# A change to a kernel

A Trainium2 kernel in Tile for eight cores. Each change is traced through the code before it is run; then its result is given, and at the end why.

## The inputs

From the reference program:

~~~python
D_MODEL = 2048
BATCH = 1
SEQ = 512
DEPTH = 1
N_META = 16
CHUNK = 128
PAD = CHUNK - N_META
A_HEADS = 8
A_DK = 64
A_DV = 2 * A_DK
Q_W = A_HEADS * 2 * A_DK
V_W = A_HEADS * A_DV
D_SSM = D_MODEL
S_HEADDIM = 64
S_HEADS = D_SSM // S_HEADDIM
S_GROUPS = 4
S_HPG = S_HEADS // S_GROUPS
S_STATE = 128
S_CONV = 4
CONV_DIM = D_SSM + 2 * S_GROUPS * S_STATE
SPLIT_SIZES = [Q_W, Q_W, V_W, V_W, D_SSM, CONV_DIM, S_HEADS, D_MODEL, D_MODEL]
P_IN = sum(SPLIT_SIZES)
SPLIT_IDX = [int(v) for v in np.cumsum(SPLIT_SIZES)[:-1]]
EPS = 1e-6
NEG = -1e30
kernel_name = 'hybrid_diffattn_ssd_gated_merge'
_first_inputs = setup_float32
_narrow_inputs = setup_float32
~~~

The reference program's inputs, by name, type and shape, before any split over the cores:

~~~text
x: bfloat16 [1, 512, 2048]
meta: bfloat16 [16, 2048]
norm_g: bfloat16 [1, 2048]
w_in: bfloat16 [1, 2048, 13344]
conv_w: bfloat16 [1, 4, 3072]
conv_b: bfloat16 [1, 3072]
dt_bias: bfloat16 [1, 32]
a_log: bfloat16 [1, 32]
d_skip: bfloat16 [1, 32]
ssm_norm_g: bfloat16 [1, 2048]
lam_q1: bfloat16 [1, 64]
lam_k1: bfloat16 [1, 64]
lam_q2: bfloat16 [1, 64]
lam_k2: bfloat16 [1, 64]
subln_g: bfloat16 [1, 128]
w_br_attn: bfloat16 [1, 1024, 2048]
w_br_ssm: bfloat16 [1, 2048, 2048]
w_out: bfloat16 [1, 2048, 2048]
final_g: bfloat16 [2048]
~~~

## The kernel

This version passes the check below.

~~~python
import math
import ml_dtypes
import numpy as np
import concourse.bass as bass
import concourse.tile as tile
from concourse import mybir
F32 = mybir.dt.float32
BF = mybir.dt.bfloat16
ACT = mybir.ActivationFunctionType
ALU = mybir.AluOpType
AX = mybir.AxisListType
D = 2048
KT = 16
NT = 4
M = 16
S = 512
L = S + M
EPS = 1e-6
GROUP = [list(range(8))]
CORES = ("core_a", "core_b", "hbm")
O_Q, O_K, O_V, O_G, O_Z = 0, 1024, 2048, 3072, 4096
O_XS, O_B, O_C, O_DT = 6144, 8192, 8704, 9216
O_MA, O_MS = 9248, 11296
def input_shard_spec():
    return {
        "w_br_attn": (None, None, CORES),
        "w_br_ssm": (None, None, CORES),
        "w_out": (None, None, CORES),
        "final_g": (CORES,),
        "ssm_norm_g": (None, CORES),
        "dt_bias": (None, CORES),
        "a_log": (None, CORES),
        "d_skip": (None, CORES),
    }
def _tables():
    i = np.arange(128)
    ident = np.eye(128, dtype=np.float32)
    tri_le = (i[:, None] <= i[None, :]).astype(np.float32)
    tri_gt = (i[:, None] > i[None, :]).astype(np.float32)
    neg = np.where(i[None, :] > i[:, None], np.float32(-1e30), np.float32(0))
    ones = np.ones((128, 128), np.float32)
    mm = np.zeros((128, 128), np.float32)
    mm[:M] = 1.0
    consts = np.concatenate([ident, tri_le, tri_gt, neg, ones, mm], axis=1).astype(ml_dtypes.bfloat16)
    j = np.arange(L)
    alibi = np.zeros((8, 2, L), np.float32)
    for h in range(8):
        s = 2.0 ** (-(h + 1))
        alibi[h, 0] = s * 128 * (j // 128)
        alibi[h, 1] = s * (j % 128)
    return consts, alibi.reshape(8, 2 * L).astype(ml_dtypes.bfloat16)
def kernel(tc, ins, outs):
    nc = tc.nc
    V, A, G, T, SY = nc.vector, nc.scalar, nc.gpsimd, nc.tensor, nc.sync
    consts_np, alibi_np = _tables()
    consts_d = nc.inline_tensor(consts_np, name="consts_tab")
    alibi_d = nc.inline_tensor(alibi_np, name="alibi_tab")
    pid = nc.partition_id()
    grp = pid // 2
    par = pid % 2
    x, w_in = ins["x"], ins["w_in"]
    out = outs[0]
    from contextlib import ExitStack
    with ExitStack() as es:
        cp = es.enter_context(tc.tile_pool(name="cp", bufs=1))
        wp = es.enter_context(tc.tile_pool(name="wp", bufs=2))
        pp = es.enter_context(tc.tile_pool(name="pp", bufs=2, space=bass.MemoryType.PSUM))
        pt = es.enter_context(tc.tile_pool(name="pt", bufs=2, space=bass.MemoryType.PSUM))
        ps = es.enter_context(tc.tile_pool(name="ps", bufs=2, space=bass.MemoryType.PSUM))
        pm = es.enter_context(tc.tile_pool(name="pm", bufs=1, space=bass.MemoryType.PSUM))
        py_ = es.enter_context(tc.tile_pool(name="py", bufs=1, space=bass.MemoryType.PSUM))
        kT = [cp.tile([128, L], BF, name=f"kT{m}") for m in range(2)]
        for m in range(2):
            G.memset(kT[m][64 * (1 - m):64 * (1 - m) + 64, :], 0.0)
        xall = cp.tile([128, NT, D], BF, name="xall")
        xt = [xall[:, t, :] for t in range(NT)]
        xflat = xall[:].rearrange("p t d -> p (t d)")
        xm_ = cp.tile([128, D], BF, name="xm", tag="w_ba")
        xm = xm_[0:M, :]
        identt = cp.tile([128, 128], BF, name="identt")
        ident = identt[:]
        con = cp.tile([128, 640], BF, name="con")
        tri_le, tri_gt = con[:, 0:128], con[:, 128:256]
        neg, ones, mmask = con[:, 256:384], con[:, 384:512], con[:, 512:513]
        rows = cp.tile([19, 128], BF, name="rows")
        rcv = cp.tile([5, 384], BF, name="rcv")
        cw, cb_ = ins["conv_w"], ins["conv_b"]
        xo = pid * 256
        bco = grp * 128 + par * 512
        def xload(t):
            SY.dma_start(out=xt[t], in_=x[0, t * 128:(t + 1) * 128, :])
        def wsrc(off, n, k0=0, k1=KT):
            return w_in[0, k0 * 128:k1 * 128, bass.ds(off, n)].rearrange("(k p) c -> p k c", p=128)
        def wload(t_, off, n, k0=0, k1=KT):
            SY.dma_start(out=t_[:, k0:k1, :], in_=wsrc(off, n, k0, k1))
        w_xs = cp.tile([128, KT, 256], BF, name="w_xs", tag="w_xs")
        w_bc = cp.tile([128, KT, 128], BF, name="w_bc")
        w_vd = cp.tile([128, KT, 132], BF, name="w_vd")
        w_kqz = cp.tile([128, 8448], BF, name="w_kqz")
        w_k = w_kqz[:, 0:2048].rearrange("p (k c) -> p k c", c=128)
        w_q = w_kqz[:, 2048:4096].rearrange("p (k c) -> p k c", c=128)
        w_z = w_kqz[:, 4096:8192].rearrange("p (k c) -> p k c", c=256)
        w_g = cp.tile([128, KT, 128], BF, name="w_g")
        w_m = cp.tile([128, KT, 512], BF, name="w_m", tag="w_m")
        dtb = cp.tile([128, 4], BF, name="dtb")
        alog = cp.tile([128, 4], BF, name="alog")
        dsk = cp.tile([128, 2], BF, name="dsk")
        lamv = cp.tile([128, 4, 64], BF, name="lamv")
        fg = cp.tile([128, 256], BF, name="fg")
        SY.dma_start(out=ident, in_=consts_d[:, 0:128])
        A.dma_start(out=rows[0:16, :], in_=ins["norm_g"][0, :].rearrange("(k c) -> k c", c=128))
        for h_ in range(2):
            SY.dma_start(out=xall[:, 0, h_ * 1024:(h_ + 1) * 1024], in_=x[0, 0:128, h_ * 1024:(h_ + 1) * 1024])
        xload(1)
        wload(w_xs, xo + O_XS, 256, 0, 8)
        wload(w_xs, xo + O_XS, 256, 8, 16)
        xload(2)
        A.dma_start(out=xm, in_=ins["meta"][:, :])
        xload(3)
        SY.dma_start(out=rcv[0:4, 0:256], in_=cw[0, :, bass.ds(xo, 256)])
        SY.dma_start(out=rcv[4:5, 0:256], in_=cb_[0:1, bass.ds(xo, 256)])
        SY.dma_start(out=rcv[0:4, 256:384], in_=cw[0, :, bass.ds(bco + 2048, 128)])
        SY.dma_start(out=rcv[4:5, 256:384], in_=cb_[0:1, bass.ds(bco + 2048, 128)])
        wload(w_bc, bco + O_B, 128)
        for m in range(2):
            o = 64 * (1 - m)
            SY.dma_start(out=kT[m][o:o + 2, :], in_=alibi_d[bass.ds(pid, 1), :].rearrange("o (a l) -> (o a) l", a=2))
        wload(w_k, pid * 128 + O_K, 128)
        wload(w_q, pid * 128 + O_Q, 128)
        A.dma_start(out=con[:], in_=consts_d[:, 128:768])
        SY.dma_start(out=w_vd[:, :, 0:128], in_=wsrc(pid * 128 + O_V, 128))
        SY.dma_start(out=w_vd[:, :, 128:132], in_=wsrc(pid * 4 + O_DT, 4))
        wload(w_g, pid * 128 + O_G, 128)
        SY.dma_start(out=dtb[:], in_=ins["dt_bias"][0:1, :].to_broadcast([128, 4]))
        SY.dma_start(out=alog[:], in_=ins["a_log"][0:1, :].to_broadcast([128, 4]))
        SY.dma_start(out=rows[16:18, :], in_=ins["ssm_norm_g"][0, :].rearrange("(k c) -> k c", c=128))
        SY.dma_start(out=rows[18:19, :], in_=ins["subln_g"][0:1, :])
        for i, n in enumerate(["lam_q1", "lam_q2", "lam_k1", "lam_k2"]):
            SY.dma_start(out=lamv[:, i, :], in_=ins[n][0:1, :].to_broadcast([128, 64]))
        for t in range(2):
            for hh in range(2):
                SY.dma_start(out=dsk[64 * hh:64 * hh + 64, t:t + 1], in_=ins["d_skip"][0:1, 2 * t + hh:2 * t + hh + 1].to_broadcast([64, 1]))
        gated = []
        def gdma(out, in_):
            gated.append(SY.dma_start(out=out, in_=in_))
        gdma(w_z, wsrc(pid * 256 + O_Z, 256))
        for i in range(0, KT, 8):
            gdma(out=w_m[:, i:i + 8, 0:256], in_=wsrc(pid * 256 + O_MA, 256, i, i + 8))
            gdma(out=w_m[:, i:i + 8, 256:512], in_=wsrc(pid * 256 + O_MS, 256, i, i + 8))
        w_o = cp.tile([128, 16, 256], BF, name="w_o")
        gdma(out=w_o[:], in_=ins["w_out"][0].rearrange("(k p) c -> p k c", p=128))
        gdma(out=fg[:], in_=ins["final_g"][:].unsqueeze(0).to_broadcast([128, 256]))
        xres = cp.tile([128, NT, 256], BF, name="xres")
        gdma(out=xres[:], in_=x[0, :, bass.ds(xo, 256)].rearrange("(t p) c -> p t c", p=128))
        w_ba = cp.tile([128, 8, 256], BF, name="w_ba", tag="w_ba")
        gdma(out=w_ba[:], in_=ins["w_br_attn"][0].rearrange("(k p) c -> p k c", p=128))
        w_bs = cp.tile([128, 16, 256], BF, name="w_bs", tag="w_xs")
        gdma(out=w_bs[:], in_=ins["w_br_ssm"][0].rearrange("(k p) c -> p k c", p=128))
        ssq = cp.tile([128, 5, 2], F32, name="ssq")
        G.memset(ssq[:], 0.0)
        epst = cp.tile([128, 1], F32, name="epst")
        G.memset(epst[:], EPS)
        nhalf = cp.tile([128, 16], F32, name="nhalf")
        G.memset(nhalf[:], -0.5)
        qT = [cp.tile([128, S], BF, name=f"qT{m}") for m in range(2)]
        raw = [cp.tile([128, 3 + L], BF, name=f"raw{i}") for i in range(3)]
        xdt = [cp.tile([128, 4, 128], BF, name=f"xdt{c}") for c in range(NT)]
        prb = [cp.tile([128, 4, 128], BF, name=f"prb{c}") for c in range(NT)]
        yg_all = [cp.tile([128, 8, 258], BF, name=f"yga{t}") for t in range(NT)]
        yg_mine = cp.tile([128, NT, 258], BF, name="yg_mine")
        oa_all = [cp.tile([128, 8, 128], BF, name=f"oaa{t}") for t in range(NT)]
        oa_mine = cp.tile([128, NT, 128], BF, name="oa_mine")
        bc_all = cp.tile([128, 8, L], BF, name="bc_all")
        bct = cp.tile([128, 2, L], BF, name="bct")
        mg_all = [xflat[:, 2048 * t:2048 * t + 2048].rearrange("p (r c f) -> p r c f", r=8, c=2) for t in range(NT)]
        mg_mine = cp.tile([128, NT, 2, 128], BF, name="mg_mine")
        f_all = [yg_all[t][:, :, 0:257] for t in range(NT)]
        f_mine = cp.tile([128, NT, 257], BF, name="f_mine")
        with tc.manual_schedule(engines={mybir.EngineType.PE, mybir.EngineType.Pool}):
            uT = cp.tile([128, KT, L], BF, name="uT", tag="uT")
            cols = cp.tile([128, 40], F32, name="cols")
            gcol = cols[:, 0:16]
            rstd = cp.tile([128, 5], F32, name="rstd")
            ms = cp.tile([128, 5], F32, name="ms")
            def sumsq(t, xa, P_):
                ja = cp.tile([128, D // 2], BF, name="ja", tag="junk")
                A.activation(ja[0:P_], xa[:, 0:1024], ACT.Square, scale=D ** -0.5, accum_out=ssq[0:P_, t, 0:1])
                jv = cp.tile([128, D // 2], BF, name="jv", tag="junkv")
                V.scalar_tensor_tensor(jv[0:P_], xa[:, 1024:], 1.0 / D, xa[:, 1024:], ALU.mult, ALU.mult, accum_out=ssq[0:P_, t, 1:2])
            def xtrans(t):
                o = M + t * 128
                for ka, kb, pool, tag in ((0, 5, pt, "pt"), (5, 11, ps, "ps"), (11, 16, pt, "pt")):
                    n = kb - ka
                    tp = pool.tile([128, n, 128], BF, name="tp", tag=tag)
                    for k in range(ka, kb):
                        T.transpose(tp[:, k - ka, :], xt[t][:, k * 128:(k + 1) * 128], ident)
                    if tag == "pt":
                        V.tensor_tensor(uT[:, ka:kb, o:o + 128], tp[:], gcol[:, ka:kb].unsqueeze(2).to_broadcast([128, n, 128]), ALU.mult)
                    else:
                        for k in range(ka, kb):
                            A.activation(uT[:, k, o:o + 128], tp[:, k - ka, :], ACT.Copy, scale=gcol[:, k:k + 1])
            pr = pm.tile([128, 64], BF, name="pr", tag="pm")
            T.transpose(pr[:, 0:16], rows[0:16, :], ident[0:16, 0:16])
            V.tensor_copy(cols[:, 0:16], pr[:, 0:16])
            for t in range(2):
                xtrans(t)
                sumsq(t, xt[t], 128)
            def mmrange(p, w, c0, a, b):
                for k in range(KT):
                    T.matmul(p[:, a:b], lhsT=w[:, k, c0:c0 + 128], rhs=uT[:, k, M + a:M + b], start=k == 0, stop=k == KT - 1)
            def mmmeta(p2, w, c0):
                for k in range(KT):
                    T.matmul(p2[:, 0:M], lhsT=w[:, k, c0:c0 + 128], rhs=uT[:, k, 0:M], start=k == 0, stop=k == KT - 1)
            pxs = [pp.tile([128, S], F32, name="p", tag="pp") for _ in range(2)]
            for i in range(2):
                mmrange(pxs[i], w_xs, i * 128, 0, 256)
                xtrans(2 + i)
                sumsq(2 + i, xt[2 + i], 128)
            tpm = pt.tile([128, 16, M], BF, name="tpm", tag="pt")
            for k in range(KT):
                T.transpose(tpm[:, k, :], xm[:, k * 128:(k + 1) * 128], ident[0:M, 0:M])
            V.tensor_tensor(uT[:, :, 0:M], tpm[:], gcol.unsqueeze(2).to_broadcast([128, 16, M]), ALU.mult)
            sumsq(4, xm, M)
            V.tensor_tensor(ms[:], ssq[:, :, 0], ssq[:, :, 1], ALU.add)
            A.activation(ms[:], ms[:], ACT.Sqrt, bias=epst[:])
            V.reciprocal(rstd[:], ms[:])
            dg = cp.tile([128, 5, 128], F32, name="dg", tag="junk")
            for t in range(5):
                V.tensor_scalar(dg[:, t, :], ident, rstd[:, t:t + 1], None, ALU.mult)
            onesf = cp.tile([128, 128], F32, name="onesf", tag="junkv")
            G.memset(onesf[:], 1.0)
            rsh = cp.tile([128, 5], F32, name="rsh")
            V.tensor_scalar_mul(rsh[:], rstd[:], 0.5)
            prc = pm.tile([128, 64], BF, name="prc", tag="pm")
            for i in range(3):
                T.transpose(prc[:, 6 * i:6 * i + 5], rcv[:, i * 128:(i + 1) * 128], ident[0:5, 0:5])
            hcv = cp.tile([128, 18], F32, name="hcv")
            V.tensor_scalar_mul(hcv[:].rearrange("p (i j) -> p i j", j=6)[:, :, 0:5], prc[:, 0:18].rearrange("p (i j) -> p i j", j=6)[:, :, 0:5], 0.5)
            def cwc(i, j):
                return hcv[:, 6 * i + j:6 * i + j + 1]
            for i in range(3):
                G.memset(raw[i][:, 0:3], 0.0)
            for m in range(2):
                o = 64 * (1 - m)
                G.memset(qT[m][o:o + 64, :], 0.0)
                G.memset(qT[m][o:o + 32, :], 1.0)
            for c in range(NT):
                G.memset(xdt[c][:], 0.0)
                G.memset(prb[c][:], 0.0)
            xsT = [cp.tile([128, L], BF, name=f"xsT{i}") for i in range(2)]
            bc_mine = cp.tile([128, L], BF, name="bc_mine")
            def conv(i, p, p2, dst):
                V.tensor_tensor(raw[i][:, 3 + M:], p, rb, ALU.mult)
                V.tensor_tensor(raw[i][:, 3:3 + M], p2[:, 0:M], rbm[:], ALU.mult)
                acc = wp.tile([128, L], F32, name="acc", tag="acc")
                A.activation(acc[:], raw[i][:, 3:], ACT.Identity, bias=cwc(i, 4), scale=cwc(i, 3))
                for j in (2, 1, 0):
                    V.scalar_tensor_tensor(acc[:], raw[i][:, j:j + L], cwc(i, j), acc[:], ALU.mult, ALU.add)
                th = wp.tile([128, L], BF, name="th", tag="th")
                A.activation(th[:], acc[:], ACT.Tanh)
                return V.scalar_tensor_tensor(dst[:], th[:], 1.0, acc[:], ALU.add, ALU.mult)
            def proj(w, c0, meta):
                p = pp.tile([128, S], F32, name="p", tag="pp")
                mmrange(p, w, c0, 0, S)
                if not meta:
                    return p
                p2 = pm.tile([128, 512], F32, name="p2", tag="pm")
                mmmeta(p2, w, c0)
                return p, p2
            pbc = ps.tile([128, 512], F32, name="pbc", tag="ps")
            mmrange(pbc, w_bc, 0, 0, S)
            pbc2 = pm.tile([128, 512], F32, name="pbc2", tag="pm")
            mmmeta(pbc2, w_bc, 0)
            for i in range(2):
                mmmeta(pbc2[:, 32 + 32 * i:64 + 32 * i], w_xs, i * 128)
            pb = py_.tile([128, 512], F32, name="pb", tag="py")
            T.matmul(pb[:], lhsT=onesf[:], rhs=dg[:, 0:4, :], start=True, stop=True)
            T.matmul(pbc2[:, 128:128 + M], lhsT=onesf[:], rhs=dg[:, 4, 0:M], start=True, stop=True)
            rb_ = cp.tile([128, S], F32, name="rb_")
            rb = rb_[:]
            rbm = cp.tile([128, M], F32, name="rbm")
            A.copy(rb, pb[:])
            V.tensor_copy(rbm[:], pbc2[:, 128:128 + M])
            bci = conv(2, pbc[:], pbc2, bc_mine)
            for g_ in gated:
                tc.add_manual_dep(g_.ins, bci.ins.name, mybir.DependencyInfo(mybir.DependencyClass.Sync, mybir.DependencyReason.DATA), reason="after bc")
            cc = es.enter_context(tc.collective(replica_groups=GROUP, shared_outs=[bc_all[:], *[y[:] for y in yg_all], *[o[:] for o in oa_all], *mg_all], sems=1 + 4 * NT))
            SB, SYG, SOA, SMG, SF = 0, 1, 1 + NT, 1 + 2 * NT, 1 + 3 * NT
            ib = cc.remote_dma_broadcast_einops(bc_all[:], bc_mine[:], remote_sem=cc.sems[SB], repeat="R p f -> S p R f")
            cc.wait_inc(cc.sems[SB], ib, acquire=[bc_all[:]])
            pq = ps.tile([128, S], F32, name="pq", tag="ps")
            mmrange(pq, w_q, 0, 0, S)
            mmmeta(pbc2[:, 96:128], w_k, 0)
            for m in range(2):
                sl = slice(64 * m, 64 * m + 64)
                V.scalar_tensor_tensor(qT[m][sl, :], pq[sl, :], 0.125, rb[sl, :], ALU.mult, ALU.mult)
            for i in range(2):
                mmrange(pxs[i], w_xs, i * 128, 256, 512)
                conv(i, pxs[i][:], pbc2[:, 32 + 32 * i:64 + 32 * i], xsT[i])
            pk = ps.tile([128, S], F32, name="pk", tag="ps")
            mmrange(pk, w_k, 0, 0, S)
            for m in range(2):
                sl = slice(64 * m, 64 * m + 64)
                V.tensor_tensor(kT[m][sl, 0:M], pbc2[sl, 96:96 + M], rbm[sl, :], ALU.mult)
                V.tensor_tensor(kT[m][sl, M:], pk[sl, :], rb[sl, :], ALU.mult)
            v = cp.tile([128, 5, 128], BF, name="v")
            dtr = cp.tile([128, 5, 4], F32, name="dtr")
            for b in range(5):
                p = ps.tile([128, 512], F32, name="pv", tag="ps")
                o = 0 if b == 0 else M + (b - 1) * 128
                for k in range(KT):
                    T.matmul(p[:, 0:132], lhsT=uT[:, k, o:o + 128], rhs=w_vd[:, k, :], start=k == 0, stop=k == KT - 1)
                rc = 4 if b == 0 else b - 1
                A.activation(v[:, b, :], p[:, 0:128], ACT.Copy, scale=rstd[:, rc:rc + 1])
                V.scalar_tensor_tensor(dtr[:, b, :], p[:, 128:132], rstd[:, rc:rc + 1], dtb[:], ALU.mult, ALU.add)
            prl = pm.tile([128, 64], BF, name="prl", tag="pm")
            T.transpose(prl[:, 0:19], rows[:, :], ident[0:19, 0:19])
            V.tensor_copy(cols[:, 16:19], prl[:, 16:19])
            shalf = cp.tile([128, 2], F32, name="shalf")
            V.tensor_scalar_mul(shalf[:], cols[:, 16:18], 0.5)
            sub4 = cp.tile([128, 1], F32, name="sub4")
            V.tensor_scalar_mul(sub4[:], cols[:, 18:19], 0.4)
            dskf = cp.tile([128, 2], F32, name="dskf")
            V.tensor_copy(dskf[:], dsk[:])
            lp = cp.tile([128, 2, 64], F32, name="lp")
            V.tensor_mul(lp[:], lamv[:, 0:2, :], lamv[:, 2:4, :])
            ld = cp.tile([128, 2], F32, name="ld")
            V.reduce_sum(ld[:], lp[:], axis=AX.X)
            A.activation(ld[:], ld[:], ACT.Exp)
            nlam = cp.tile([128, 1], F32, name="nlam")
            V.scalar_tensor_tensor(nlam[:], ld[:, 1:2], -0.2, ld[:, 0:1], ALU.add, ALU.subtract)
            g_sil = cp.tile([128, S], BF, name="g_sil")
            zy = cp.tile([128, 2, S], BF, name="zy", tag="junkv")
            gm = cp.tile([128, NT, 512], BF, name="gm", tag="junk")
            def silu_evac(p, dst):
                h_ = wp.tile([128, L], F32, name="zh", tag="acc")
                V.tensor_tensor(h_[:, 0:S], p[:], rb, ALU.mult)
                th_ = wp.tile([128, L], BF, name="zt", tag="th")
                A.activation(th_[:, 0:S], h_[:, 0:S], ACT.Tanh, scale=0.5)
                V.scalar_tensor_tensor(dst, th_[:, 0:S], 1.0, h_[:, 0:S], ALU.add, ALU.mult)
            def fillers():
                for w, c0, dst in ((w_g, 0, g_sil[:]), (w_z, 0, zy[:, 0, :]), (w_z, 128, zy[:, 1, :])):
                    p = pp.tile([128, S], F32, name="p", tag="pp")
                    for k in range(KT):
                        T.matmul(p[:], lhsT=w[:, k, c0:c0 + 128], rhs=uT[:, k, M:], start=k == 0, stop=k == KT - 1)
                        if k == KT - 1:
                            silu_evac(p, dst)
                        yield
                for t in range(NT):
                    p = pp.tile([128, S], F32, name="p", tag="pp")
                    for k in range(KT):
                        T.matmul(p[:], lhsT=uT[:, k, M + t * 128:M + (t + 1) * 128], rhs=w_m[:, k, :], start=k == 0, stop=k == KT - 1)
                        if k == KT - 1:
                            A.activation(gm[:, t, :], p[:], ACT.Tanh, scale=rsh[:, t:t + 1])
                        yield
            fgen = fillers()
            fcount = [0]
            def F(n):
                for _ in range(n):
                    if next(fgen, 0) == 0:
                        return
                    fcount[0] += 1
            oss = cp.tile([128, NT], F32, name="oss")
            osb = xflat[:, 6144:7168].bitcast(F32).rearrange("p (t c) -> p t c", t=NT)
            sa = cp.tile([128, 5, 4], F32, name="sa")
            A.activation(sa[:], dtr[:], ACT.Abs)
            A.activation(sa[:], sa[:], ACT.Exp, scale=-1.0)
            A.activation(sa[:], sa[:], ACT.Ln, bias=1.0)
            dt = cp.tile([128, 5, 4], F32, name="dt")
            V.scalar_tensor_tensor(dt[:], dtr[:], 0.0, sa[:], ALU.max, ALU.add)
            mmf = cp.tile([128, 1], F32, name="mmf")
            V.tensor_copy(mmf[:], mmask)
            V.tensor_scalar(dt[:, 0, :], dt[:, 0, :], mmf[:], None, ALU.mult)
            ea = cp.tile([128, 4], F32, name="ea")
            A.activation(ea[:], alog[:], ACT.Exp)
            dab = cp.tile([128, 5, 4], BF, name="dab")
            V.scalar_tensor_tensor(dab[:], dt[:], -1.0, ea[:].unsqueeze(1).to_broadcast([128, 5, 4]), ALU.mult, ALU.mult)
            tl = cp.tile([128, NT, 4, 128], BF, name="tl")
            for c in range(NT):
                (V if c < 2 else G).tensor_tensor(tl[:, c], tri_le.unsqueeze(1).to_broadcast([128, 4, 128]),
                                                  dab[:, c + 1, :].unsqueeze(2).to_broadcast([128, 4, 128]), ALU.mult)
            pd = pm.tile([128, 512], F32, name="pd", tag="pm")
            T.matmul(pd[:, 0:20], lhsT=tri_gt, rhs=dab[:], start=True, stop=True)
            T.matmul(pd[:, 32:52], lhsT=ones, rhs=dab[:], start=True, stop=True)
            dst_ = cp.tile([128, 5, 4], F32, name="dst_")
            A.activation(dst_[:], pd[:, 0:20], ACT.Exp)
            dec = cp.tile([128, 5, 4], F32, name="dec")
            A.activation(dec[:], pd[:, 32:52], ACT.Exp)
            dtd = cp.tile([128, 5, 4], F32, name="dtd")
            V.tensor_mul(dtd[:], dt[:], dst_[:])
            V.tensor_copy(bct[:], bc_all[:, bass.ds(grp * 2, 2), :])
            bT, cT = bct[:, 0, :], bct[:, 1, :]
            def chunk_off(c):
                return 0 if c == 0 else M + (c - 1) * 128
            stp = {}
            def tp(c):
                o = chunk_off(c)
                tpx = pt.tile([128, 3, 128], BF, name="tpx", tag="pt")
                T.transpose(tpx[:, 0, :], xsT[0][:, o:o + 128], ident)
                T.transpose(tpx[:, 1, :], xsT[1][:, o:o + 128], ident)
                T.transpose(tpx[:, 2, :], bT[:, o:o + 128], ident)
                xk = tpx[:, 0:2, :].rearrange("p t (h e) -> p (t h) e", h=2)
                if c < 4:
                    btok = wp.tile([128, 128], BF, name="btok")
                    A.copy(btok[:], tpx[:, 2, :])
                    xdec = wp.tile([128, 4, 64], BF, name="xdec")
                    V.tensor_tensor(xdec[:], xk, dtd[:, c, :].unsqueeze(2).to_broadcast([128, 4, 64]), ALU.mult)
                    stp[c] = (btok, xdec)
                if c > 0:
                    for hh in range(2):
                        V.tensor_tensor(xdt[c - 1][:, hh::2, hh * 64:hh * 64 + 64], tpx[:, 0:2, hh * 64:hh * 64 + 64],
                                        dt[:, c, hh::2].unsqueeze(2).to_broadcast([128, 2, 64]), ALU.mult)
            st_prev = [None]
            def pst(c):
                btok, xdec = stp[c]
                pst = pm.tile([128, 512], F32, name="pst", tag="pm")
                T.matmul(pst[:, 0:256], lhsT=btok[:], rhs=xdec[:], start=True, stop=True)
                st = wp.tile([128, 4, 64], F32, name="st")
                pv_ = pst[:, 0:256].rearrange("p (h e) -> p h e", h=4)
                if c == 0:
                    V.tensor_copy(st[:], pv_)
                else:
                    for h in range(4):
                        V.scalar_tensor_tensor(st[:, h, :], st_prev[0][:, h, :], dec[:, c, h:h + 1], pv_[:, h, :], ALU.mult, ALU.add)
                st_prev[0] = st
                for hh in range(2):
                    G.tensor_copy(prb[c][:, hh::2, hh * 64:hh * 64 + 64], st[:, hh::2, :])
            cst = {}
            def C(c):
                o = chunk_off(c)
                py = py_.tile([128, 512], F32, name="py", tag="py")
                T.matmul(py[:, 256:384], lhsT=bT[:, o:o + 128], rhs=cT[:, o:o + 128], start=True, stop=True)
                lce = wp.tile([128, 2, 4, 128], BF, name="lce")
                for j in range(2):
                    pg = ps.tile([128, 4, 128], F32, name="pg", tag="ps")
                    T.matmul(pg[:], lhsT=(tri_gt, ones)[j], rhs=tl[:, c - 1], start=True, stop=True)
                    A.activation(lce[:, j], pg[:], ACT.Exp)
                cbm = wp.tile([128, 128], BF, name="cbm")
                V.tensor_tensor(cbm[:], py[:, 256:384], tri_le, ALU.mult)
                V.tensor_tensor(lce[:, 0], lce[:, 0], cbm[:].unsqueeze(1).to_broadcast([128, 4, 128]), ALU.mult)
                V.tensor_tensor(lce[:, 1], lce[:, 1], cT[:, o:o + 128].unsqueeze(1).to_broadcast([128, 4, 128]), ALU.mult)
                cst[c] = (py, lce)
            def Y(c):
                o = chunk_off(c)
                py, lce = cst[c]
                lm, ce = lce[:, 0], lce[:, 1]
                for t in range(2):
                    n = 0
                    for h in (2 * t, 2 * t + 1):
                        T.matmul(py[:, t * 128:(t + 1) * 128], lhsT=xdt[c - 1][:, h, :], rhs=lm[:, h, :], start=n == 0, stop=False)
                        n += 1
                    for h in (2 * t, 2 * t + 1):
                        T.matmul(py[:, t * 128:(t + 1) * 128], lhsT=prb[c - 1][:, h, :], rhs=ce[:, h, :], start=False, stop=n == 3)
                        n += 1
                ysl = slice((c - 1) * 128, c * 128)
                yg = wp.tile([128, 2, 128], BF, name="yg")
                for t in range(2):
                    V.scalar_tensor_tensor(yg[:, t, :], xsT[t][:, o:o + 128], dskf[:, t:t + 1], py[:, t * 128:(t + 1) * 128], ALU.mult, ALU.add)
                V.tensor_tensor(yg[:], yg[:], zy[:, :, ysl], ALU.mult)
                sq = wp.tile([128, 2, 128], BF, name="sq")
                A.activation(sq[:], yg[:], ACT.Square, scale=0.5)
                for t in range(2):
                    V.tensor_scalar(yg_mine[:, c - 1, t * 128:(t + 1) * 128], yg[:, t, :], shalf[:, t:t + 1], None, ALU.mult)
                cst[c] = sq
            def Pq(c):
                t = c - 1
                sq = cst[c]
                pss = pm.tile([128, 512], F32, name="pss", tag="pm")
                for j in range(2):
                    T.matmul(pss[:, 0:1], lhsT=sq[:, j, :], rhs=ones[:, 0:1], start=j == 0, stop=j == 1)
                V.tensor_copy(yg_mine[:, t, 256:257], pss[:, 0:1])
                V.tensor_tensor(yg_mine[:, t, 257:258], pss[:, 0:1], yg_mine[:, t, 256:257], ALU.subtract)
                i1 = cc.remote_dma_broadcast_einops(yg_all[t][:], yg_mine[:, t], remote_sem=cc.sems[SYG + t], repeat="R p f -> S p R f")
                cc.wait_inc(cc.sems[SYG + t], i1, acquire=[yg_all[t][:]])
            aT = w_kqz[:, 0:2560].rearrange("p (b s) -> p b s", b=5)
            wbcf = w_bc[:].rearrange("p k c -> p (k c)")
            At = [w_kqz[:, 2560:3200], w_kqz[:, 3200:3840], wbcf[:, 0:640], wbcf[:, 640:1280]]
            At = [a_.rearrange("p (b s) -> p b s", b=5) for a_ in At]
            for i in range(NT):
                G.memset(At[i][:, 0, :], 0.0)
            oss = cp.tile([128, NT], F32, name="oss")
            om = cp.tile([128, NT], F32, name="om")
            orr = cp.tile([128, NT], F32, name="orr")
            osb_ = {}
            def Sc(i):
                w = min(M + 128 * (i + 1), 512)
                Sp = [ps.tile([128, 512], F32, name="Sp", tag="ps") for _ in range(2)]
                qs = slice(128 * i, 128 * i + 128)
                d0 = M + 128 * i
                last = i == NT - 1
                if last:
                    Sx = pm.tile([128, 512], F32, name="Sx", tag="pm")
                for m in range(2):
                    T.matmul(Sp[m][:, 0:w], lhsT=qT[m][:, qs], rhs=kT[m][:, 0:w], start=True, stop=False)
                    T.matmul(Sp[m][:, d0:w], lhsT=ident, rhs=neg[:, 0:w - d0], start=False, stop=True)
                    if last:
                        T.matmul(Sx[:, m * M:m * M + M], lhsT=qT[m][:, qs], rhs=kT[m][:, 512:L], start=True, stop=False)
                        T.matmul(Sx[:, m * M:m * M + M], lhsT=ident, rhs=neg[:, 128 - M:], start=False, stop=True)
                nm = wp.tile([128, 2], F32, name="nm")
                for m in range(2):
                    V.tensor_reduce(nm[:, m:m + 1], Sp[m][:, 0:w], axis=AX.X, op=ALU.max, negate=True)
                if last:
                    nm2 = wp.tile([128, 2], F32, name="nm2")
                    V.tensor_reduce(nm2[:], Sx[:, 0:2 * M].rearrange("p (m c) -> p m c", m=2), axis=AX.X, op=ALU.max, negate=True)
                    V.tensor_tensor(nm[:], nm[:], nm2[:], ALU.min)
                P = wp.tile([128, 2, L], BF, name="P")
                sm = wp.tile([128, 2], F32, name="sm")
                for m in range(2):
                    A.activation(P[:, m, 0:w], Sp[m][:, 0:w], ACT.Exp, bias=nm[:, m:m + 1], accum_out=sm[:, m:m + 1])
                if last:
                    sm2 = wp.tile([128, 2], F32, name="sm2")
                    for m in range(2):
                        A.activation(P[:, m, 512:L], Sx[:, m * M:m * M + M], ACT.Exp, bias=nm[:, m:m + 1], accum_out=sm2[:, m:m + 1])
                    V.tensor_add(sm[:], sm[:], sm2[:])
                r = wp.tile([128, 2], F32, name="r")
                V.reciprocal(r[:], sm[:])
                V.tensor_tensor(r[:, 1:2], r[:, 1:2], nlam[:], ALU.mult)
                wf = M + 128 * (i + 1)
                P1 = wp.tile([128, L], BF, name="P1", tag="th")
                V.tensor_scalar(P1[:, 0:wf], P[:, 1, 0:wf], r[:, 1:2], None, ALU.mult)
                V.scalar_tensor_tensor(At[i][:, 0, 0:M], P[:, 0, 0:M], r[:, 0:1], P1[:, 0:M], ALU.mult, ALU.add)
                V.scalar_tensor_tensor(At[i][:, 1:i + 2, :], P[:, 0, M:wf].rearrange("p (b c) -> p b c", c=128), r[:, 0:1],
                                       P1[:, M:wf].rearrange("p (b c) -> p b c", c=128), ALU.mult, ALU.add)
            def Tr(i):
                qs = slice(128 * i, 128 * i + 128)
                tpa = pt.tile([128, 5, 128], BF, name="tpa", tag="pt")
                for b in range(i + 2):
                    T.transpose(tpa[:, b, :], At[i][:, b, :], ident)
                A.copy(aT[:, 0:i + 2, qs], tpa[:, 0:i + 2, :])
            def O(i):
                qs = slice(128 * i, 128 * i + 128)
                po = pm.tile([128, 512], F32, name="po", tag="pm")
                for b in range(i + 2):
                    T.matmul(po[:, 0:128], lhsT=aT[:, b, qs], rhs=v[:, b, :], start=b == 0, stop=b == i + 1)
                osb = wp.tile([128, 128], F32, name="osb")
                V.tensor_copy(osb[:], po[:, 0:128])
                oj = wp.tile([128, 128], F32, name="oj")
                A.activation(oj[:], osb[:], ACT.Square, accum_out=oss[:, i:i + 1])
                V.tensor_scalar(om[:, i:i + 1], oss[:, i:i + 1], 1.0 / 128, EPS, ALU.mult, ALU.add)
                G.tensor_tensor(orr[:, i:i + 1], om[:, i:i + 1], nhalf[:, 0:1], ALU.pow)
                on = wp.tile([128, 128], BF, name="on")
                V.tensor_scalar(on[:], osb[:], orr[:, i:i + 1], None, ALU.mult)
                osb_[i] = on
            def N(i):
                tpo = pt.tile([128, 128], BF, name="tpo", tag="pt")
                T.transpose(tpo[:], osb_[i][:], ident)
                V.scalar_tensor_tensor(oa_mine[:, i], tpo[:], sub4[:], g_sil[:, i * 128:(i + 1) * 128], ALU.mult, ALU.mult)
                i2 = cc.remote_dma_broadcast_einops(oa_all[i][:], oa_mine[:, i], remote_sem=cc.sems[SOA + i], repeat="R p f -> S p R f")
                cc.wait_inc(cc.sems[SOA + i], i2, acquire=[oa_all[i][:]])
            Sc(0)
            F(6)
            tp(0)
            F(5)
            Sc(1)
            pst(0)
            tp(1)
            F(6)
            Tr(0)
            pst(1)
            tp(2)
            F(6)
            O(0)
            pst(2)
            tp(3)
            F(5)
            Tr(1)
            pst(3)
            tp(4)
            F(6)
            Sc(2)
            O(1)
            N(0)
            F(8)
            C(1)
            F(6)
            N(1)
            Tr(2)
            F(4)
            Y(1)
            O(2)
            F(6)
            Pq(1)
            C(2)
            F(6)
            N(2)
            Sc(3)
            Y(2)
            F(8)
            Pq(2)
            C(3)
            F(6)
            Tr(3)
            Y(3)
            F(5)
            O(3)
            Pq(3)
            C(4)
            F(6)
            N(3)
            Y(4)
            F(6)
            Pq(4)
            F(200)
            rgp = cp.tile([128, 4, 4], F32, name="rgp")
            fss = cp.tile([128, NT], F32, name="fss")
            mbs = {}
            def branch(t):
                ts_ = slice(t * 128, (t + 1) * 128)
                rg = wp.tile([128, 4], F32, name="rg")
                V.tensor_reduce(rg[:], yg_all[t][:, :, 256:258].rearrange("p (g r) f -> p g r f", r=2), axis=AX.XY, op=ALU.add)
                V.tensor_scalar(rg[:], rg[:], 1.0 / 512, EPS, ALU.mult, ALU.add)
                G.tensor_tensor(rgp[:, t], rg[:], nhalf[:, 0:4], ALU.pow)
                acc = wp.tile([128, 256], F32, name="sacc", tag="sacc")
                for gp in range(2):
                    py = ps.tile([128, 2, 256], F32, name="pys", tag="ps")
                    for gi in range(2):
                        for j in range(4):
                            r_ = 2 * (2 * gp + gi) + j // 2
                            c_ = j % 2
                            T.matmul(py[:, gi, :], lhsT=yg_all[t][:, r_, c_ * 128:(c_ + 1) * 128], rhs=w_bs[:, 2 * r_ + c_, :], start=j == 0, stop=j == 3)
                    for gi in range(2):
                        gq = 2 * gp + gi
                        sc = rgp[:, t, gq:gq + 1]
                        if gq == 0:
                            V.tensor_scalar(acc[:], py[:, gi, :], sc, None, ALU.mult)
                        else:
                            V.scalar_tensor_tensor(acc[:], py[:, gi, :], sc, acc[:], ALU.mult, ALU.add)
                pa = pp.tile([128, S], F32, name="p", tag="pp")
                for h in range(8):
                    T.matmul(pa[:, 0:256], lhsT=oa_all[t][:, h, :], rhs=w_ba[:, h, :], start=h == 0, stop=h == 7)
                ma = wp.tile([128, 256], F32, name="ma", tag="ma")
                V.scalar_tensor_tensor(ma[:], gm[:, t, 0:256], 1.0, pa[:, 0:256], ALU.add, ALU.mult)
                V.scalar_tensor_tensor(acc[:], gm[:, t, 256:512], 1.0, acc[:], ALU.add, ALU.mult)
                mb = wp.tile([128, 256], BF, name="mb")
                V.tensor_tensor(mb[:], acc[:], ma[:], ALU.add)
                mbs[t] = mb
            def mgsend(t):
                tpm2 = pt.tile([128, 2, 128], BF, name="tpm2", tag="pt")
                for c in range(2):
                    T.transpose(tpm2[:, c, :], mbs[t][:, c * 128:(c + 1) * 128], ident)
                A.activation(mg_mine[:, t], tpm2[:], ACT.Copy, scale=0.5)
                i3 = cc.remote_dma_broadcast_einops(mg_all[t], mg_mine[:, t], remote_sem=cc.sems[SMG + t], repeat="R p c f -> S p R c f")
                cc.wait_inc(cc.sems[SMG + t], i3, acquire=[mg_all[t]])
            def outproj(t):
                p = pp.tile([128, S], F32, name="p", tag="pp")
                T.matmul(p[:, 0:256], lhsT=ident, rhs=xres[:, t, :], start=True, stop=False)
                for k in range(16):
                    T.matmul(p[:, 0:256], lhsT=mg_all[t][:, k // 2, k % 2, :], rhs=w_o[:, k, :], start=False, stop=k == 15)
                hj = wp.tile([128, 256], F32, name="hj", tag="ma")
                A.activation(hj[:], p[:, 0:256], ACT.Square, accum_out=fss[:, t:t + 1])
                V.tensor_tensor(f_mine[:, t, 0:256], p[:, 0:256], fg[:], ALU.mult)
                V.tensor_copy(f_mine[:, t, 256:257], fss[:, t:t + 1])
                i4 = cc.remote_dma_broadcast_einops(f_all[t], f_mine[:, t], remote_sem=cc.sems[SF + t], repeat="R p f -> S p R f")
                cc.wait_inc(cc.sems[SF + t], i4, acquire=[f_all[t]])
            obs = cp.tile([128, NT, 8, 256], BF, name="obs", tag="uT")
            def final(t):
                tot = wp.tile([128, 1], F32, name="tot")
                V.reduce_sum(tot[:], f_all[t][:, :, 256], axis=AX.X)
                fr = wp.tile([128, 1], F32, name="fr")
                A.activation(tot[:], tot[:], ACT.Sqrt, bias=epst[:], scale=1.0 / D)
                V.reciprocal(fr[:], tot[:])
                ob = obs[:, t]
                if t < NT - 1:
                    V.tensor_scalar(ob, f_all[t][:, :, 0:256], fr[:], None, ALU.mult)
                    SY.dma_start(out=out[0, t * 128:(t + 1) * 128, :], in_=ob.rearrange("p r c -> p (r c)"))
                else:
                    V.tensor_scalar(ob[:, 0:5], f_all[t][:, 0:5, 0:256], fr[:], None, ALU.mult)
                    A.activation(ob[:, 5:8], f_all[t][:, 5:8, 0:256], ACT.Copy, scale=fr[:])
                    SY.dma_start(out=out[0, t * 128:(t + 1) * 128, 0:1280], in_=ob[:, 0:5].rearrange("p r c -> p (r c)"))
                    SY.dma_start(out=out[0, t * 128:(t + 1) * 128, 1280:], in_=ob[:, 5:8].rearrange("p r c -> p (r c)"))
            branch(0)
            branch(1)
            mgsend(0)
            branch(2)
            mgsend(1)
            branch(3)
            mgsend(2)
            outproj(0)
            mgsend(3)
            with tc.manual_schedule(engines={mybir.EngineType.DVE, mybir.EngineType.Activation, mybir.EngineType.SP}):
                outproj(1)
                final(0)
                outproj(2)
                final(1)
                outproj(3)
                final(2)
                final(3)
~~~

## The check

Each version is built for the chip and then run in the instruction-level simulator with its race detector on. The run must end, and the outputs must be finite and agree with the reference within bounds. A version can fail by a data race, a semaphore race, a deadlock, NaN or inf, wrong values, a read of memory that it has not written, or a refusal by the build. The simulator fills memory that was never written with NaN and refuses most reads of bytes that still belong to an earlier tile. Tile gives a tile its slot at its first write; tiles of one tag take their slots in the order in which the code first writes them, while other ready work may be reordered; a deadlock over slots is found when the kernel is built.

## Change 1, to the kernel above

~~~diff
--- before.py
+++ after.py
@@ -95,7 +95,8 @@
             SY.dma_start(out=t_[:, k0:k1, :], in_=wsrc(off, n, k0, k1))
         w_xs = cp.tile([128, KT, 256], BF, name="w_xs", tag="w_xs")
         w_bc = cp.tile([128, KT, 128], BF, name="w_bc")
-        w_vd = cp.tile([128, KT, 132], BF, name="w_vd")
+        w_v = cp.tile([128, KT, 128], BF, name="w_v")
+        w_dt = cp.tile([128, KT, 4], BF, name="w_dt")
         w_kqz = cp.tile([128, 8448], BF, name="w_kqz")
         w_k = w_kqz[:, 0:2048].rearrange("p (k c) -> p k c", c=128)
         w_q = w_kqz[:, 2048:4096].rearrange("p (k c) -> p k c", c=128)
@@ -125,11 +126,11 @@
         for m in range(2):
             o = 64 * (1 - m)
             SY.dma_start(out=kT[m][o:o + 2, :], in_=alibi_d[bass.ds(pid, 1), :].rearrange("o (a l) -> (o a) l", a=2))
+        wload(w_q, pid * 128 + O_Q, 128)
+        wload(w_dt, pid * 4 + O_DT, 4)
         wload(w_k, pid * 128 + O_K, 128)
-        wload(w_q, pid * 128 + O_Q, 128)
         A.dma_start(out=con[:], in_=consts_d[:, 128:768])
-        SY.dma_start(out=w_vd[:, :, 0:128], in_=wsrc(pid * 128 + O_V, 128))
-        SY.dma_start(out=w_vd[:, :, 128:132], in_=wsrc(pid * 4 + O_DT, 4))
+        wload(w_v, pid * 128 + O_V, 128)
         wload(w_g, pid * 128 + O_G, 128)
         SY.dma_start(out=dtb[:], in_=ins["dt_bias"][0:1, :].to_broadcast([128, 4]))
         SY.dma_start(out=alog[:], in_=ins["a_log"][0:1, :].to_broadcast([128, 4]))
@@ -255,7 +256,12 @@
                 acc = wp.tile([128, L], F32, name="acc", tag="acc")
                 A.activation(acc[:], raw[i][:, 3:], ACT.Identity, bias=cwc(i, 4), scale=cwc(i, 3))
                 for j in (2, 1, 0):
-                    V.scalar_tensor_tensor(acc[:], raw[i][:, j:j + L], cwc(i, j), acc[:], ALU.mult, ALU.add)
+                    if i == 2:
+                        V.scalar_tensor_tensor(acc[:], raw[i][:, j:j + L], cwc(i, j), acc[:], ALU.mult, ALU.add)
+                    else:
+                        tap = taps[:, (3 * i + j) % 2, :]
+                        A.activation(tap, raw[i][:, j:j + L], ACT.Copy, scale=cwc(i, j))
+                        G.tensor_tensor(acc[:], acc[:], tap, ALU.add)
                 th = wp.tile([128, L], BF, name="th", tag="th")
                 A.activation(th[:], acc[:], ACT.Tanh)
                 return V.scalar_tensor_tensor(dst[:], th[:], 1.0, acc[:], ALU.add, ALU.mult)
@@ -290,10 +296,33 @@
             cc.wait_inc(cc.sems[SB], ib, acquire=[bc_all[:]])
             pq = ps.tile([128, S], F32, name="pq", tag="ps")
             mmrange(pq, w_q, 0, 0, S)
+            pdt = py_.tile([128, 512], F32, name="pdt", tag="py")
+            for b in range(5):
+                o = 0 if b == 0 else M + (b - 1) * 128
+                for k in range(KT):
+                    T.matmul(pdt[:, 4 * b:4 * b + 4], lhsT=uT[:, k, o:o + 128], rhs=w_dt[:, k, :], start=k == 0, stop=k == KT - 1)
+            dtr = cp.tile([128, 5, 4], F32, name="dtr")
+            V.scalar_tensor_tensor(dtr[:, 0, :], pdt[:, 0:4], rstd[:, 4:5], dtb[:], ALU.mult, ALU.add)
+            V.tensor_tensor(dtr[:, 1:5, :], pdt[:, 4:20].rearrange("p (b c) -> p b c", c=4), rstd[:, 0:4].unsqueeze(2).to_broadcast([128, 4, 4]), ALU.mult)
+            V.tensor_tensor(dtr[:, 1:5, :], dtr[:, 1:5, :], dtb[:].unsqueeze(1).to_broadcast([128, 4, 4]), ALU.add)
             mmmeta(pbc2[:, 96:128], w_k, 0)
             for m in range(2):
                 sl = slice(64 * m, 64 * m + 64)
                 V.scalar_tensor_tensor(qT[m][sl, :], pq[sl, :], 0.125, rb[sl, :], ALU.mult, ALU.mult)
+            sa = cp.tile([128, 5, 4], F32, name="sa")
+            A.activation(sa[:], dtr[:], ACT.Abs)
+            A.activation(sa[:], sa[:], ACT.Exp, scale=-1.0)
+            A.activation(sa[:], sa[:], ACT.Ln, bias=1.0)
+            dt = cp.tile([128, 5, 4], F32, name="dt")
+            V.scalar_tensor_tensor(dt[:], dtr[:], 0.0, sa[:], ALU.max, ALU.add)
+            mmf = cp.tile([128, 1], F32, name="mmf")
+            V.tensor_copy(mmf[:], mmask)
+            V.tensor_scalar(dt[:, 0, :], dt[:, 0, :], mmf[:], None, ALU.mult)
+            ea = cp.tile([128, 4], F32, name="ea")
+            A.activation(ea[:], alog[:], ACT.Exp)
+            dab = cp.tile([128, 5, 4], BF, name="dab")
+            V.scalar_tensor_tensor(dab[:], dt[:], -1.0, ea[:].unsqueeze(1).to_broadcast([128, 5, 4]), ALU.mult, ALU.mult)
+            taps = cp.tile([128, 2, L], F32, name="taps", tag="junk")
             for i in range(2):
                 mmrange(pxs[i], w_xs, i * 128, 256, 512)
                 conv(i, pxs[i][:], pbc2[:, 32 + 32 * i:64 + 32 * i], xsT[i])
@@ -304,15 +333,6 @@
                 V.tensor_tensor(kT[m][sl, 0:M], pbc2[sl, 96:96 + M], rbm[sl, :], ALU.mult)
                 V.tensor_tensor(kT[m][sl, M:], pk[sl, :], rb[sl, :], ALU.mult)
             v = cp.tile([128, 5, 128], BF, name="v")
-            dtr = cp.tile([128, 5, 4], F32, name="dtr")
-            for b in range(5):
-                p = ps.tile([128, 512], F32, name="pv", tag="ps")
-                o = 0 if b == 0 else M + (b - 1) * 128
-                for k in range(KT):
-                    T.matmul(p[:, 0:132], lhsT=uT[:, k, o:o + 128], rhs=w_vd[:, k, :], start=k == 0, stop=k == KT - 1)
-                rc = 4 if b == 0 else b - 1
-                A.activation(v[:, b, :], p[:, 0:128], ACT.Copy, scale=rstd[:, rc:rc + 1])
-                V.scalar_tensor_tensor(dtr[:, b, :], p[:, 128:132], rstd[:, rc:rc + 1], dtb[:], ALU.mult, ALU.add)
             prl = pm.tile([128, 64], BF, name="prl", tag="pm")
             T.transpose(prl[:, 0:19], rows[:, :], ident[0:19, 0:19])
             V.tensor_copy(cols[:, 16:19], prl[:, 16:19])
@@ -339,6 +359,16 @@
                 A.activation(th_[:, 0:S], h_[:, 0:S], ACT.Tanh, scale=0.5)
                 V.scalar_tensor_tensor(dst, th_[:, 0:S], 1.0, h_[:, 0:S], ALU.add, ALU.mult)
             def fillers():
+                for b in range(5):
+                    p = pp.tile([128, S], F32, name="p", tag="pp")
+                    o = 0 if b == 0 else M + (b - 1) * 128
+                    for k in range(KT):
+                        T.matmul(p[:, 0:128], lhsT=uT[:, k, o:o + 128], rhs=w_v[:, k, :], start=k == 0, stop=k == KT - 1)
+                        if k == KT - 1:
+                            rc = 4 if b == 0 else b - 1
+                            A.activation(v[:, b, :], p[:, 0:128], ACT.Copy, scale=rstd[:, rc:rc + 1])
+                        if k % 4 == 3:
+                            yield
                 for w, c0, dst in ((w_g, 0, g_sil[:]), (w_z, 0, zy[:, 0, :]), (w_z, 128, zy[:, 1, :])):
                     p = pp.tile([128, S], F32, name="p", tag="pp")
                     for k in range(KT):
@@ -362,19 +392,6 @@
                     fcount[0] += 1
             oss = cp.tile([128, NT], F32, name="oss")
             osb = xflat[:, 6144:7168].bitcast(F32).rearrange("p (t c) -> p t c", t=NT)
-            sa = cp.tile([128, 5, 4], F32, name="sa")
-            A.activation(sa[:], dtr[:], ACT.Abs)
-            A.activation(sa[:], sa[:], ACT.Exp, scale=-1.0)
-            A.activation(sa[:], sa[:], ACT.Ln, bias=1.0)
-            dt = cp.tile([128, 5, 4], F32, name="dt")
-            V.scalar_tensor_tensor(dt[:], dtr[:], 0.0, sa[:], ALU.max, ALU.add)
-            mmf = cp.tile([128, 1], F32, name="mmf")
-            V.tensor_copy(mmf[:], mmask)
-            V.tensor_scalar(dt[:, 0, :], dt[:, 0, :], mmf[:], None, ALU.mult)
-            ea = cp.tile([128, 4], F32, name="ea")
-            A.activation(ea[:], alog[:], ACT.Exp)
-            dab = cp.tile([128, 5, 4], BF, name="dab")
-            V.scalar_tensor_tensor(dab[:], dt[:], -1.0, ea[:].unsqueeze(1).to_broadcast([128, 5, 4]), ALU.mult, ALU.mult)
             tl = cp.tile([128, NT, 4, 128], BF, name="tl")
             for c in range(NT):
                 (V if c < 2 else G).tensor_tensor(tl[:, c], tri_le.unsqueeze(1).to_broadcast([128, 4, 128]),
@@ -547,8 +564,14 @@
                 V.scalar_tensor_tensor(oa_mine[:, i], tpo[:], sub4[:], g_sil[:, i * 128:(i + 1) * 128], ALU.mult, ALU.mult)
                 i2 = cc.remote_dma_broadcast_einops(oa_all[i][:], oa_mine[:, i], remote_sem=cc.sems[SOA + i], repeat="R p f -> S p R f")
                 cc.wait_inc(cc.sems[SOA + i], i2, acquire=[oa_all[i][:]])
+            rgp = cp.tile([128, 4, 4], F32, name="rgp")
+            def RG(t):
+                rg = wp.tile([128, 4], F32, name="rg")
+                V.tensor_reduce(rg[:], yg_all[t][:, :, 256:258].rearrange("p (g r) f -> p g r f", r=2), axis=AX.XY, op=ALU.add)
+                V.tensor_scalar(rg[:], rg[:], 1.0 / 512, EPS, ALU.mult, ALU.add)
+                G.tensor_tensor(rgp[:, t], rg[:], nhalf[:, 0:4], ALU.pow)
             Sc(0)
-            F(6)
+            F(10)
             tp(0)
             F(5)
             Sc(1)
@@ -595,21 +618,18 @@
             O(3)
             Pq(3)
             C(4)
+            RG(0)
             F(6)
             N(3)
             Y(4)
             F(6)
             Pq(4)
+            RG(1)
             F(200)
-            rgp = cp.tile([128, 4, 4], F32, name="rgp")
             fss = cp.tile([128, NT], F32, name="fss")
             mbs = {}
             def branch(t):
                 ts_ = slice(t * 128, (t + 1) * 128)
-                rg = wp.tile([128, 4], F32, name="rg")
-                V.tensor_reduce(rg[:], yg_all[t][:, :, 256:258].rearrange("p (g r) f -> p g r f", r=2), axis=AX.XY, op=ALU.add)
-                V.tensor_scalar(rg[:], rg[:], 1.0 / 512, EPS, ALU.mult, ALU.add)
-                G.tensor_tensor(rgp[:, t], rg[:], nhalf[:, 0:4], ALU.pow)
                 acc = wp.tile([128, 256], F32, name="sacc", tag="sacc")
                 for gp in range(2):
                     py = ps.tile([128, 2, 256], F32, name="pys", tag="ps")
@@ -668,16 +688,18 @@
                     A.activation(ob[:, 5:8], f_all[t][:, 5:8, 0:256], ACT.Copy, scale=fr[:])
                     SY.dma_start(out=out[0, t * 128:(t + 1) * 128, 0:1280], in_=ob[:, 0:5].rearrange("p r c -> p (r c)"))
                     SY.dma_start(out=out[0, t * 128:(t + 1) * 128, 1280:], in_=ob[:, 5:8].rearrange("p r c -> p (r c)"))
-            branch(0)
-            branch(1)
-            mgsend(0)
-            branch(2)
-            mgsend(1)
-            branch(3)
-            mgsend(2)
-            outproj(0)
-            mgsend(3)
             with tc.manual_schedule(engines={mybir.EngineType.DVE, mybir.EngineType.Activation, mybir.EngineType.SP}):
+                branch(0)
+                RG(2)
+                branch(1)
+                RG(3)
+                mgsend(0)
+                branch(2)
+                mgsend(1)
+                branch(3)
+                mgsend(2)
+                outproj(0)
+                mgsend(3)
                 outproj(1)
                 final(0)
                 outproj(2)
~~~

### Trace

1. The hunks in order.
 - `w_vd` splits into `w_v` [128,16,128] and `w_dt` [128,16,4].
 - Load order becomes `w_q`, `w_dt`, `w_k`, `con`, `w_v`.
 - `conv` for i = 0, 1 uses ScalarE products into `taps` and GpSimd adds into `acc`; i = 2 keeps VectorE.
 - A new `pdt` (PSUM tag "py") holds the dt projection; `dtr`, `sa`, `dt`, `mmf`, `ea` and `dab` move earlier; `taps` takes tag "junk".
 - The old v/dt loop (tag "ps") goes; v moves into `fillers()` (tag "pp"), yielding when `k % 4 == 3`.
 - `RG(t)` is cut out of `branch`; the first `F(6)` becomes `F(10)`; `RG(0)` and `RG(1)` go into the main sequence.
 - `branch`, `RG(2)`, `RG(3)`, `mgsend` and `outproj(0)` move inside the second `manual_schedule`.

2. Weights. `w_vd` was 16*132*2 = 4224 bytes a partition; `w_v` and `w_dt` are 4096 + 128 = 4224. Does any reader use the old name? The loop with `w_vd` is removed; the new readers are `rhs=w_dt[:, k, :]` and `rhs=w_v[:, k, :]`. Both tiles are fully loaded by `wload` with default k0 = 0, k1 = 16. That closes it.

3. `taps`. Tag "junk" in `cp` has one slot, used by `ja`, `dg`, `taps` and `gm` in that order. Its maximum grows from 4096 to 2*528*4 = 4224 bytes, 128 more. `dg` is last read by the `pb` and `pbc2` matmuls, traced before `conv(0)`. Indices `(3 * i + j) % 2`: i = 0 gives 0, 1, 0 for j = 2, 1, 0; i = 1 gives 1, 0, 1. Could the third product overwrite one still being added? Slot 0 is rewritten at j = 0 after the `G.tensor_tensor` of j = 2, and Tile tracks that WAR dependency. `gm` is first written only in the last filler group, after both convs. GpSimd reads and writes SBUF only here, so the Trainium skill's PSUM page (GpSimd has no PSUM access) is not offended.

4. `pdt`. Tag "py" has one bank. `pb` is read by `A.copy(rb, pb[:])` before `pdt` takes the slot, and the next user is `py` in `C(1)`, after the three VectorE reads of `pdt`. Groups b = 0..4 write columns 0:4, 4:8, up to 16:20, all in one bank. Does each `start` damage the previous group? The Trainium skill on PSUM says the flag clears written-bits and not data, and each group runs all 16 matmuls before the next begins. The sums stay intact. The last block has o = 16 + 384 = 400 and reads uT columns 400:528, within L = 528. Each VectorE instruction takes a single PSUM tensor.

5. Moved dt chain. `dtr[:, 0, :]` uses `rstd[:, 4:5]`, and rows 1..4 use `rstd[:, 0:4]`, matching the old `rc`. `alog`, `dtb` and `mmask` are loaded earlier in the code. `tl`, `pd` and `dtd` find `dab` and `dt` already written.

6. PSUM slots for v. The filler `p` takes tag "pp" with two banks, held before by the two `pxs` tiles. Those are last read in `conv(0)` and `conv(1)`, ahead of the fillers on PE. The chain conv → GpSimd adds → th does not wait on a filler, so no cycle appears.

7. Filler order and counts. The generator now yields 5*4 = 20 times for v, then 16 for `w_g`, 16 for `w_z` at 0, 16 for `w_z` at 128, then 64 for `w_m`. Evacuations are traced at: v[4] on call 20, `g_sil` on call 36, `zy[:, 0]` on call 52, `zy[:, 1]` on call 68. Each `next` returns None from `yield`, and None == 0 is false, so `F(n)` advances n calls.
 Calls along the sequence: F(10) 10, F(5) 15, F(6) 21, F(6) 27, then `O(0)`. Is v ready? It needs v[0] and v[1], done by call 8; all of v is done at call 20. That holds.
 F(5) 32, F(6) 38, then `Sc(2)`, `O(1)`, `N(0)`. `N(0)` reads `g_sil`, written on call 36, so 38 suffices by two calls.

8. Continuing: F(8) 46, `C(1)`, F(6) 52, `N(1)`, `Tr(2)`, F(4) 56, `Y(1)`. What does `Y(1)` read? `V.tensor_tensor(yg[:], yg[:], zy[:, :, ysl], ALU.mult)` reads both `zy[:, 0, 0:128]` and `zy[:, 1, 0:128]`. The first was written on call 52. The second is written by `silu_evac(p, dst)` with `dst = zy[:, 1, :]` only at call 68; at call 56 the fourth matmul of that group has just been issued. The writer is traced 12 calls after the reader.

9. Check against the earlier version: its counts were 6+5+6+6+5+6+8+6+4 = 52 before `Y(1)`, and its three silu groups ended on call 48. So the old sequence had four calls to spare; the new one adds 20 calls in front and only 4 to the F budget. No other F argument changes in the diff between `Sc(0)` and `Y(1)`.

10. Could dependency tracking save it? Tile takes order from the traced code: a read traced before the write becomes the write's WAR predecessor, so the write is held behind the read. The read has no producer for `zy[:, 1]`. `zy` has tag "junkv" with one slot, earlier held by `jv` (2048 bytes) and `onesf` (512 bytes). `zy[:, 1]` is bytes 1024..2047 of that slot, last filled by `jv`. So the bytes read were not written as `zy`, and they still carry an earlier tile's data, which the simulator refuses.

11. Later places. At `Y(2)`: 56+6+6 = 68 calls, so the second half exists by then; only the first chunk misses. `RG(0)` follows `Pq(1)` by several steps and reads `yg_all[0]` behind its `wait_inc`; `RG(1)` follows `Pq(2)`. `branch(t)` reads `rgp[:, t]` after `RG(t)` for t = 0, 1, 2, 3. GpSimd in program order sees `RG(0)` before the `Pq(4)` send, but depends only on sends from `Pq(1)`, so no core waits on a later step of another. In the manual tail, `outproj(0)` needs `mgsend(0)`, issued earlier on every core.

12. Weighing. The slot, bank and cross-core changes close. The read in step 8 happens on every schedule and core, since it follows from trace order alone. The run is expected to stop at the multiply by `zy` in `Y(1)`, on bytes `zy` has not yet written.

Verdict before the run: it reads memory that it has not written, or goes out of bounds (chance of passing: 3 in 100).

### Result

The version read memory that it had not written, or went out of bounds.

~~~text
concourse.bass_interp.WorkerFailure: Worker process crashed during simulation: 1 (exit code 1), 2 (exit code 1), 3 (exit code 1), 4 (exit code 1), 5 (exit code 1), 6 (exit code 1), 7 (exit code 1), 8 (exit code 1)
Worker 1 raised RuntimeError: Attempt to read data for sbuf tensor zy_771 (id: 104) accessed memory that's potentially conflicting with
- jv_391 (line 189, id: 71)
- jv_413 (line 189, id: 73)
~~~

## Trying a fix

Steps 8 to 10 found this. `zy_771` is the tile that `Y(1)` reads; `jv_391` and `jv_413`, line 189, are the earlier "junkv" tiles still owning its second half. The repair must supply the 12 missing calls before `Y(1)`, so `F(4)` becomes `F(16)`.

~~~diff
--- before.py
+++ after.py
@@ -599,5 +599,5 @@
             N(1)
             Tr(2)
-            F(4)
+            F(16)
             Y(1)
             O(2)
~~~

The calls before `Y(1)` become 52 + 16 = 68, and call 68 traces the write of `zy[:, 1, :]` before its yield, so the margin is exact. `N(0)` at call 38 still follows call 36, and `F(200)` drains the rest. No tile grows. The earlier fillers only use the two "pp" banks and rotating work tiles. What remains is a fault in the `RG` moves or the manual tail that the crash hid. Chance of passing: 88 in 100.

The patched version passed the check.

The run confirms that 68 calls before `Y(1)` suffice in the simulator; the patched version was not run on a chip. The patch cures the order: the write of `zy[:, 1, :]` is now traced before the multiply, so Tile makes the multiply wait for it. It gives up spread: twelve filler calls move ahead of `Y(1)`, and `F(200)` drains 21 instead of 33. The forecast's "only use the two "pp" banks and rotating work tiles" is false: fillers also write `v`, `g_sil`, `zy` and `gm`.

## Why change 1 failed

The deciding rule comes from the code's order and the check's statement: Tile orders by traced order, so a write traced after a read follows it, and the read finds whatever the slot held before.

In the kernel before the change the same lines were protected by the count alone: 52 calls, against the 48 that `zy` needed.

On a chip the multiply would use leftover squares in `zy`'s place, giving wrong values (not run).

The trace in hindsight. Steps 7 to 10 decided it: counts 36, 52, 68 and 56 all recount, and the tag sharing is what the message reports. The message lists only `jv`, fitting the 512 bytes of `onesf`.

Step 4 is false in "the three VectorE reads of `pdt`": two instructions read `pdt`; the third adds `dtb` to `dtr` and takes no PSUM tensor. Its conclusion stands.

The patched version settles, in the simulator only, the doubts over `taps`, `pdt`, the "pp" slots and the `RG` moves, all of which it keeps unchanged. No second fault was named.

To carry over. When work is prepended to a generator that is drained by hand-set counts, recount the call on which each later output is written against the calls issued before its first reader. Check every slice that reader takes.
